# A change to a kernel

A Trainium2 kernel in raw Bass. Each change is traced through the code before it is run; then its result is given, and at the end why.

## The inputs

From the reference program:

~~~python
D_MODEL = 2048
BATCH = 1
SEQ = 256
DEPTH = 1
N_MIXERS = 2
GM_WIDTH = D_MODEL
GM_GROUPS = 8
GM_GROUP_DIM = GM_WIDTH // GM_GROUPS
GM_CHUNK = 128
NSA_HEAD_DIM = 128
NSA_HEADS = D_MODEL // NSA_HEAD_DIM
NSA_KV_HEADS = 4
NSA_GQA = NSA_HEADS // NSA_KV_HEADS
CMP_LEN = 32
CMP_STRIDE = 16
SEL_BLK = 64
SEL_TOPN = 16
SEL_LOCAL = 2
WINDOW = 512
Q_BLK = 128
FORCE = 1.0e4
NSA_Q_DIM = NSA_HEADS * NSA_HEAD_DIM
NSA_KV_DIM = NSA_KV_HEADS * NSA_HEAD_DIM
NSA_IN_DIM = NSA_Q_DIM + 6 * NSA_KV_DIM + 3 * NSA_HEADS
N_GROUPS = 4
EXP_PER_GROUP = 8
N_EXPERTS = N_GROUPS * EXP_PER_GROUP
TOP_K = 2
D_EXPERT = 512
MOE_BLK = 256
EPS = 1e-6
NEG = -1e30
kernel_name = "hybrid_gmlp_nsa_hmoe"
_drawn_inputs = setup_inputs
def setup_inputs(seed: int = 0) -> dict:
    key = jax.random.key(seed)
    keys = list(jax.random.split(key, 32))
    def nrm(shape, scale):
        return jax.random.normal(keys.pop(), shape, jnp.float32) * scale
    n_a = (DEPTH + N_MIXERS - 1) // N_MIXERS
    n_b = DEPTH // N_MIXERS
    Dh = NSA_HEAD_DIM
    return {
        "x": nrm((BATCH, SEQ, D_MODEL), 1.0),
        "norm_mix": 1.0 + nrm((DEPTH, D_MODEL), 0.02),
        "norm_ffn": 1.0 + nrm((DEPTH, D_MODEL), 0.02),
        "norm_final": 1.0 + nrm((D_MODEL,), 0.02),
        "a_w_in": nrm((n_a, D_MODEL, 2 * GM_WIDTH), D_MODEL ** -0.5),
        "a_ln_g": 1.0 + nrm((n_a, GM_WIDTH), 0.02),
        "a_ln_b": nrm((n_a, GM_WIDTH), 0.02),
        "a_w_s": nrm((n_a, GM_GROUPS, GM_CHUNK, GM_CHUNK), GM_CHUNK ** -0.5),
        "a_b_s": 1.0 + nrm((n_a, GM_GROUPS, GM_CHUNK), 0.02),
        "a_w_out": nrm((n_a, GM_WIDTH, D_MODEL), GM_WIDTH ** -0.5),
        "b_w_in": nrm((n_b, D_MODEL, NSA_IN_DIM), D_MODEL ** -0.5),
        "b_ck_pe": nrm((n_b, CMP_LEN, Dh), 0.1),
        "b_ck_w1": nrm((n_b, CMP_LEN * Dh, Dh), (CMP_LEN * Dh) ** -0.5),
        "b_ck_w2": nrm((n_b, Dh, Dh), Dh ** -0.5),
        "b_cv_pe": nrm((n_b, CMP_LEN, Dh), 0.1),
        "b_cv_w1": nrm((n_b, CMP_LEN * Dh, Dh), (CMP_LEN * Dh) ** -0.5),
        "b_cv_w2": nrm((n_b, Dh, Dh), Dh ** -0.5),
        "b_w_out": nrm((n_b, NSA_Q_DIM, D_MODEL), NSA_Q_DIM ** -0.5),
        "r_w_group": nrm((DEPTH, D_MODEL, N_GROUPS), D_MODEL ** -0.5),
        "r_b_group": nrm((DEPTH, N_GROUPS), 0.01),
        "r_w_exp": nrm((DEPTH, D_MODEL, N_EXPERTS), D_MODEL ** -0.5),
        "r_b_exp": nrm((DEPTH, N_EXPERTS), 0.01),
        "e_w_gate": nrm((DEPTH, N_EXPERTS, D_MODEL, D_EXPERT), D_MODEL ** -0.5),
        "e_w_up": nrm((DEPTH, N_EXPERTS, D_MODEL, D_EXPERT), D_MODEL ** -0.5),
        "e_w_down": nrm((DEPTH, N_EXPERTS, D_EXPERT, D_MODEL), D_EXPERT ** -0.5),
    }
def setup_inputs(seed=0):
    import zlib
    import numpy as np
    out = dict(_drawn_inputs(seed))
    spreads = {}
    factors = {'norm_final': 7.455,
     'a_ln_g': 20.812,
     'a_ln_b': 18.211,
     'a_b_s': 10.853,
     'r_b_group': 20.909,
     'r_b_exp': 16.46,
     'norm_ffn': 6.285}
    for name, (base, spread) in spreads.items():
        noise = np.random.default_rng([zlib.crc32(name.encode()), seed]).standard_normal(out[name].shape)
        drawn = base * np.exp(spread * noise) if base else spread * noise
        out[name] = jnp.asarray(drawn.astype(out[name].dtype))
    for name, factor in factors.items():
        out[name] = (out[name] * factor).astype(out[name].dtype)
    return out
~~~

## The kernel

This version passes the check below. Parts that the changes do not touch are left out, as marked.

~~~python
from contextlib import ExitStack
import concourse.bass as bass
from concourse import mybir
F32 = mybir.dt.float32
F32R = mybir.dt.float32r
I32 = mybir.dt.int32
BF16 = mybir.dt.bfloat16
ALU = mybir.AluOpType
ACT = mybir.ActivationFunctionType
AX_X = mybir.AxisListType.X
P = 128
EPS = 1e-6
CAP = 32
BIG = 1.0e30
def hybrid_layer(nc, x, norm_mix, norm_ffn, norm_final, w_in, ln_g, ln_b, w_s, b_s, w_out,
                 r_w_group, r_b_group, r_w_exp, r_b_exp, e_gate, e_up, e_down, out):
    _, T, D = x.shape
    NT = T // P
    KD = D // P
    NBLK = 512
    NB = D // NBLK
    GRP = w_s.shape[1]
    GD = D // GRP
    NGRP = r_w_group.shape[2]
    NEXP = r_w_exp.shape[2]
    EPG = NEXP // NGRP
    NR = NGRP + NEXP
    FE = e_gate.shape[3]
    FT = FE // P
    NC = 12
    KC = 4
    NDBL = 6
    HC = 8
    NQ = P // CAP
    MAXP = T // CAP
    assert (NT, KD, NB, FT, NQ, GD, NGRP * EPG) == (2, 16, 4, 4, 4, 256, NEXP)
    with ExitStack() as ctx:
        def sem(name):
            return ctx.enter_context(nc.semaphore(name))
        def sb(name, shape, dt=F32, stack=ctx):
            return stack.enter_context(nc.sbuf_tensor(name, shape, dt))
        ring = sb("ring", [P, NC, 2048])
        h = sb("h", [P, NT, D])
        v = sb("v", [P, NT, D])
        ident = sb("ident", [P, P])
        iota_cap = sb("iota_cap", [P, CAP])
        before = sb("before", [P, P], BF16)
        ones_bf = sb("ones_bf", [P, P], BF16)
        ones = sb("ones", [P, P])
        w_router = sb("w_router", [P, KD, NR])
        b_router = sb("b_router", [P, NR])
        col_rows = sb("col_rows", [2 * KD + GRP, P])
        cols_T = sb("cols_T", [P, 2 * KD + GRP])
        g_mix, g_ffn, bias_s = cols_T[:, 0:KD], cols_T[:, KD:2 * KD], cols_T[:, 2 * KD:2 * KD + GRP]
        v_stats = sb("v_stats", [P, NT, NB, 6])
        v_mean_var = sb("v_mean_var", [P, NT, 2])
        rows = sb("rows", [P, 12, NT])
        sumsq_h = sb("sumsq_h", [P, NT, NB])
        sumsq_o = sb("sumsq_o", [P, NT, NB])
        eps_col = sb("eps_col", [P, 1])
        iota_e = sb("iota_e", [P, NT, NEXP])
        mask = sb("mask", [P, NT, NEXP], BF16)
        rank_of = sb("rank_of", [P, NT, NEXP])
# ... lines 64 to 68 left out
        rstd_x, rms_x, ssq_x, rstd_v, std_v = (rows[:, i, :] for i in range(5))
        rstd_h, rms_h, ssq_h, rstd_o, rms_o, ssq_o = (rows[:, i, :] for i in range(5, 11))
        with ExitStack() as mixer:
            xT_hi = sb("xT_hi", [P, KD, T], F32R, mixer)
            xT_lo = sb("xT_lo", [P, KD, T], F32R, mixer)
            w_raw = sb("w_raw", [P, 4, 2, NBLK], F32, mixer)
            w_hi = sb("w_hi", [P, 2, 2, NBLK], F32R, mixer)
            w_lo = sb("w_lo", [P, 2, 2, NBLK], F32R, mixer)
            u = sb("u", [P, 2, NT, NBLK], F32, mixer)
            h_T = u[:, 0, :, :].rearrange("p a (b t) -> p (a b) t", t=T)
            square = u[:, 1, :, :]
        acc = sb("acc", [P, NT, D])
        late = sb("late", [P, 4, 2048])
        y = sb("y", [P, D])
        xeT = sb("xeT", [P, KC, NQ, CAP])
        gu = sb("gu", [P, 256])
        silu_g = sb("silu_g", [P, 2, 2 * CAP])
        hT = sb("hT", [P, 2, 2 * CAP])
        scatT = sb("scatT", [P, NT, P])
        scatT_x = sb("scatT_x", [CAP, NT, P])
        scat = sb("scat", [P, NT, P])
        scat_x = sb("scat_x", [P, NT, CAP])
        sel = sb("sel", [P, NT, CAP])
        iota_pass = sb("iota_pass", [P, CAP])
        with ExitStack() as router:
            lg = sb("lg", [P, NT, NR], F32, router)
            rt = sb("rt", [P, 12, NT, NEXP], F32, router)
            rc = sb("rc", [P, 8, NT], F32, router)
            rx = sb("rx", [P, 4, NEXP], F32, router)
        y_x = sb("y_x", [CAP, D])
        xe = w_router[:, :, :].rearrange("p k n -> p (k n)")[:, 0:NBLK]
        g_final = ring[:, 0, :]
        ws_raw = ring[:, 9, 0:GRP * P].rearrange("p (g s) -> p g s", g=GRP)
        ws_T = ring[:, 9, GRP * P:2 * GRP * P].rearrange("p (g s) -> p g s", g=GRP)
        g_ln, b_ln = ring[:, 10, :], ring[:, 11, :]
        bank = [ctx.enter_context(nc.psum_tensor(f"bank{i}", [P, NBLK], F32)) for i in range(8)]
        Z = [[bank[0], bank[1]], [bank[2], bank[3]]]
        X = bank[4:8]
        L = bank[6:8]
        R = bank[4]
        COUNTS = slice(128, 128 + NEXP)
        O = bank[0:4]
        XE, GU, TR, Y = bank[4], bank[5], bank[6], bank[7]
        x_in = [sem(f"x_in{q}") for q in range(NB)]
        raw_in = [sem(f"raw_in{s}") for s in range(4)]
        chunk_in = [sem(f"chunk_in{c}") for c in range(NC)]
        chunk_in_odd = [sem(f"chunk_in_odd{c}") for c in range(NDBL)]
        cols_in, cols_ps, cols_done = sem("cols_in"), sem("cols_ps"), sem("cols_done")
        ws_in, router_in, ln_in, final_in = sem("ws_in"), sem("router_in"), sem("ln_in"), sem("final_in")
        consts, ws_masked = sem("consts"), sem("ws_masked")
        xt_ps, xt_hi, xt_lo = sem("xt_ps"), sem("xt_hi"), sem("xt_lo")
        hi_done, lo_done, w_used = sem("hi_done"), sem("lo_done"), sem("w_used")
        v_ready, u_ready, y_done = sem("v_ready"), sem("u_ready"), sem("y_done")
        ln_step, ln_done, var_done, std_done = sem("ln_step"), sem("ln_done"), sem("var_done"), sem("std_done")
        wst_ps, wst_done = sem("wst_ps"), sem("wst_done")
        sv_ps, sv_done = sem("sv_ps"), sem("sv_done")
        yt_ps, yt_hi, yt_lo = sem("yt_ps"), sem("yt_hi"), sem("yt_lo")
        sumsq_x_done, rms_x_done, rstd_x_done = sem("sumsq_x_done"), sem("rms_x_done"), sem("rstd_x_done")
        h_done, sumsq_h_done = sem("h_done"), sem("sumsq_h_done")
        ht_ps, ht_act, ht_dve = sem("ht_ps"), sem("ht_act"), sem("ht_dve")
        router_w_ready, count_f_ready = sem("router_w_ready"), sem("count_f_ready")
        ssq_h_done, rms_h_done = sem("ssq_h_done"), sem("rms_h_done")
        logits_ps, mask_done, ranks_ps, exp_in, exp_done = (
            sem("logits_ps"), sem("mask_done"), sem("ranks_ps"), sem("exp_in"), sem("exp_done"))
        r_step, counts_ready, extra_ready, p_step = (
            sem("r_step"), sem("counts_ready"), sem("extra_ready"), sem("p_step"))
        acc_init, iota_moved = sem("acc_init"), sem("iota_moved")
        extras_over = sem("extras_over")
        chunk_used, no_more_passes = sem("chunk_used"), sem("no_more_passes")
        out_ready_act, acc_g_done = sem("out_ready_act"), sem("acc_g_done")
        ssq_o_done, ssq_o_sum, rms_o_done, rstd_o_done, out_ready, out_stored = (
            sem("ssq_o_done"), sem("ssq_o_sum"), sem("rms_o_done"), sem("rstd_o_done"), sem("out_ready"), sem("out_stored"))
        class PassSems:
            def __init__(self, s):
                self.sel = sem(f"sel_ready{s}")
                self.xe_ps = sem(f"xe_ps{s}")
                self.xe = sem(f"xe_ready{s}")
                self.xeT_ps = sem(f"xeT_ps{s}")
                self.xeT = sem(f"xeT_ready{s}")
                self.gu_ps = sem(f"gu_ps{s}")
                self.gu = sem(f"gu_ready{s}")
                self.tr_ps = sem(f"tr_ps{s}")
                self.silu = sem(f"silu_ready{s}")
                self.hT = sem(f"hT_ready{s}")
                self.y_ps = sem(f"y_ps{s}")
                self.y = sem(f"y_ready{s}")
                self.scat_ps = sem(f"scat_ps{s}")
                self.scatT = sem(f"scatT_ready{s}")
                self.scattered = sem(f"scattered{s}")
                self.o_free = sem(f"o_free{s}")
        first, extra = PassSems(""), PassSems("_x")
        def adds_done(n_scatters):
            return n_scatters * NT * NB + NB
        def w_in_half(col, hc):
            return w_in[0, hc * 2 * P:(hc + 1) * 2 * P, bass.ds(col, NBLK)].rearrange("(j p) n -> p j n", p=P)
        def w_out_half(col, hc):
            return w_out[0, hc * 2 * P:(hc + 1) * 2 * P, col:col + NBLK].rearrange("(j p) n -> p j n", p=P)
        def expert_chunk(e, c):
            if c < 8:
                w, k = (e_gate, e_up)[c % 2], c // 2
                return w[0, e, k * KC * P:(k + 1) * KC * P, :].rearrange("(j p) n -> p j n", p=P)
            return e_down[0, e, (c - 8) * P:(c - 7) * P, :]
        def slot_of(c, odd):
            if odd and c < NDBL:
                return v[:, c, :] if c < NT else late[:, c - NT, :]
            return ring[:, c, :]
        def load_chunk(sp, e, c, odd):
            dst = slot_of(c, odd)
            if c < 8:
                dst = dst.rearrange("p (j n) -> p j n", j=KC)
            sp.dma_start(dst, expert_chunk(e, c)).then_inc((chunk_in_odd if odd and c < NDBL else chunk_in)[c], 16)
        def wait_chunk(pe, c, g, q):
            if c >= NDBL:
                pe.wait_ge(chunk_in[c], 16 * (NQ * g + q + 1))
            else:
                pe.wait_ge((chunk_in, chunk_in_odd)[q % 2][c], 16 * (NQ // 2 * g + q // 2 + 1))
        def experts(eng, run_pass, scatter, after_extra, at_start=None, before_extra=None):
            with eng.Fori(0, NEXP // NQ) as g:
                for q in range(NQ):
                    e = NQ * g + q
                    count = eng.value_load(count_i[0:1, bass.ds(e, 1)], min_val=0, max_val=T)
                    if at_start is not None:
                        with eng.If(count <= CAP):
                            at_start()
                        with eng.Else():
                            eng.nop()
                    run_pass(first, e, q, e, g)
                    with eng.If(count > CAP):
                        eng.wait_ge(extra_ready, 1)
                        eng.wait_ge(first.y, e + 1)
                        eng.wait_ge(first.o_free, NT * NB * g + NB)
                        n_extra = eng.value_load(extra_i[0:1, bass.ds(e, 1)], min_val=1, max_val=MAXP - 1)
                        n_before = eng.value_load(extra_before_i[0:1, bass.ds(e, 1)], min_val=0,
                                                  max_val=T * 2 // CAP)
                        if before_extra is not None:
                            before_extra()
                        with eng.Fori(0, n_extra) as i:
                            run_pass(extra, n_before + i, q, e, g)
                            scatter(extra, n_before + i)
                        eng.wait_ge(extra.o_free, adds_done(n_before + n_extra))
                        after_extra()
                    with eng.Else():
                        eng.nop()
                scatter(first, g)
        block = ctx.enter_context(nc.Block())
        @block.sync
        def _(sp):
            def load_half(src, n, hc, fresh=False):
                if not fresh:
                    sp.wait_ge(lo_done, HC * n + hc - 3)
                sp.dma_start(w_raw[:, hc % 4, :, :], src).then_inc(raw_in[hc % 4], 16)
            for q in range(NB):
                cols = slice(q * NBLK, (q + 1) * NBLK)
                sp.dma_start(h[:, :, cols], x[0, :, cols].rearrange("(t p) d -> p t d", p=P)).then_inc(x_in[q], 16)
                load_half(w_in_half(D, q), 0, q, fresh=True)
            for n in range(2 * NB):
                col = D + n * NBLK if n < NB else (n - NB) * NBLK
                for hc in range(4 if n == 0 else 0, HC):
                    load_half(w_in_half(col, hc), n, hc)
                load_chunk(sp, 0, n, False)
            for n in range(NB):
                for hc in range(HC):
                    load_half(w_out_half(n * NBLK, hc), 2 * NB + n, hc)
                c = 2 * NB + n
                if c == 9:
                    sp.wait_ge(sv_ps, NT * GRP // 2)
                if c == 10:
                    sp.wait_ge(ln_done, NT * NB)
                load_chunk(sp, 0, c, False)
                if n in (1, 2):
                    if n == 1:
                        sp.wait_ge(yt_ps, KD // 2)
                    load_chunk(sp, 1, n - 1, True)
            def load_expert(e, odd):
                is_1 = isinstance(e, int)
                for c in range(NT if is_1 else 0, NC):
                    if c == 0:
                        sp.wait_ge(no_more_passes, e - 1)
                    if c == NDBL:
                        sp.wait_ge(no_more_passes, e)
                    if c < NDBL:
                        if not is_1:
                            sp.wait_ge(chunk_used, (NC - 3) * (e - 2) + c // 2 * 2 + 2)
                    elif c < 8:
                        sp.wait_ge(first.gu_ps, e)
                    elif c == NC - 1:
                        sp.wait_ge(first.y_ps, e)
                    else:
                        sp.wait_ge(chunk_used, (NC - 3) * (e - 1) + c - 1)
                    load_chunk(sp, e, c, odd)
            sp.wait_ge(w_used, 3 * NB * HC)
            load_expert(1, True)
            with sp.Fori(1, NEXP // 2) as m:
                load_expert(2 * m, False)
                load_expert(2 * m + 1, True)
            sp.dma_start(g_final, norm_final.rearrange("(a d) -> a d", a=1).partition_broadcast(P)
                         ).then_inc(final_in, 16)
            for t in range(NT):
                for j in range(2):
                    sp.wait_ge((out_ready, out_ready_act)[j], t + 1)
                    cols = slice(j * D // 2, (j + 1) * D // 2)
                    sp.dma_start(out[0, t * P:(t + 1) * P, cols], acc[:, t, cols]).then_inc(out_stored, 16)
            sp.wait_ge(out_stored, 16 * NT * 2)
        @block.gpsimd
        def _(pool):
            pool.memset(ones[:, :], 1.0).then_inc(p_step, 1)
            pool.memset(eps_col[:, :], EPS).then_inc(consts, 1)
            pool.wait_ge(p_step, 1)
            pool.affine_select(out=ident[:, :], in_=ones[:, :], compare_op=ALU.is_equal, fill=0.0, base=0,
                               pattern=[[-1, P]], channel_multiplier=1).then_inc(consts, 1)
            pool.dma_start(ws_raw, w_s[0].rearrange("g t s -> t g s")).then_inc(ws_in, 16)
            pool.dma_start(w_router[:, :, 0:NGRP], r_w_group[0].rearrange("(k p) n -> p k n", p=P)).then_inc(router_in, 16)
            pool.dma_start(w_router[:, :, NGRP:NR], r_w_exp[0].rearrange("(k p) n -> p k n", p=P)).then_inc(router_in, 16)
            pool.dma_start(b_router[:, 0:NGRP], r_b_group.partition_broadcast(P)).then_inc(router_in, 16)
            pool.dma_start(b_router[:, NGRP:NR], r_b_exp.partition_broadcast(P)).then_inc(router_in, 16)
            pool.dma_start(g_ln, ln_g.partition_broadcast(P)).then_inc(ln_in, 16)
            pool.dma_start(b_ln, ln_b.partition_broadcast(P)).then_inc(ln_in, 16)
            pool.affine_select(out=before[:, :], in_=ones[:, :], compare_op=ALU.is_gt, fill=0.0, base=0,
                               pattern=[[1, P]], channel_multiplier=-1).then_inc(consts, 1)
            pool.memset(ones_bf[:, :], 1.0).then_inc(consts, 1)
            pool.iota(iota_cap[:, :], pattern=[[1, CAP]], base=0, channel_multiplier=0,
                      allow_small_or_imprecise_dtypes=True).then_inc(consts, 1)
            pool.iota(iota_e[:, :, :], pattern=[[0, NT], [1, NEXP]], base=0, channel_multiplier=0,
                      allow_small_or_imprecise_dtypes=True).then_inc(consts, 1)
            pool.wait_ge(router_in, 16 * 4)
            pool.wait_ge(cols_done, 1)
# ... lines 295 to 301 left out
            for t in range(NT):
                pool.tensor_copy(acc[:, t, :], h[:, t, :]).then_inc(acc_init, 1)
            steps = [1]
            def then_step(ins):
                ins.then_inc(p_step, 1)
                steps[0] += 1
                pool.wait_ge(p_step, steps[0])
# ... lines 309 to 324 left out
        IDENT_READY, ALL_CONSTS = 2, 6
        @block.scalar
        def _(act):
# ... lines 328 to 332 left out
            act.wait_ge(cols_done, 1)
            def hi_half(n, hc, fresh=False):
                if not fresh:
                    act.wait_ge(w_used, HC * n + hc - 1)
                act.wait_ge(raw_in[hc % 4], 16 * (2 * n + hc // 4 + 1))
                act.copy(w_hi[:, hc % 2, :, :], w_raw[:, hc % 4, :, :]).then_inc(hi_done, 1)
            def gelu_block(n, parity, dst, done):
                act.wait_ge(w_used, HC * (n + 1))
                for t in range(NT):
                    act.activation(dst(t), Z[parity][t][:, :], ACT.Gelu_apprx_tanh,
                                   scale=rstd_x[:, t:t + 1]).then_inc(done, 1)
            def square_x(t):
                act.activation(v[:, t, :], h[:, t, :], ACT.Square, accum_out=ssq_x[:, t:t + 1]).then_inc(sumsq_x_done, 1)
            for hc in range(HC):
                for k in (2 * hc, 2 * hc + 1):
# ... lines 348 to 359 left out
            with act.Fori(0, NB // 2) as m:
                for i in range(2):
                    n = 2 * m + 1 + i
                    hi_half(n, 0)
                    hi_half(n, 1)
                    gelu_block(n - 1, i, lambda t: v[:, t, bass.ds((2 * m + i) * NBLK, NBLK)], v_ready)
                    for hc in range(2, HC):
                        hi_half(n, hc)
# ... lines 368 to 384 left out
            def bias_v(i):
                g, t = i // NT * 2, i % NT
                act.wait_ge(sv_ps, i + 1)
                for j in range(2):
                    r = act.activation(v[:, t, (g + j) * GD:(g + j + 1) * GD], X[i % 4][:, j * GD:(j + 1) * GD],
                                       ACT.Identity, bias=bias_s[:, g + j:g + j + 1])
                r.then_inc(sv_done, 1)
# ... lines 392 to 401 left out
            def yT_hi(i):
                act.wait_ge(w_used, HC * (2 * NB - 1) + i + 1)
                act.wait_ge(yt_ps, i + 1)
                act.copy(xT_hi[:, 2 * i:2 * i + 2, :], X[i % 4][:, :].rearrange("p (k t) -> p k t", k=2)
                         ).then_inc(yt_hi, 1)
# ... lines 407 to 420 left out
            def sumsq_block(b):
                for t in range(NT):
                    act.wait_ge(h_done, NT * b + t + 1)
                    act.activation(square[:, t, :], h[:, t, b * NBLK:(b + 1) * NBLK], ACT.Square,
                                   accum_out=sumsq_h[:, t, b:b + 1]).then_inc(sumsq_h_done, 1)
            def hT_first(b):
                act.wait_ge(ht_ps, 2 * b + 1)
                act.copy(h_T[:, 0:2, :], X[0][:, :].rearrange("p (k t) -> p k t", k=2)).then_inc(ht_act, 1)
# ... lines 429 to 440 left out
            act.activation(rows[:, 11, 0:1], eps_col[:, :], ACT.Exp)
            for i in range(2):
                act.wait_ge(exp_in, i + 1)
                src = (rt[:, 1, :, 0:NGRP], rc[:, 4, :])[i]
                act.activation((rt[:, 2, :, 0:NGRP], rc[:, 5, :])[i], src, ACT.Exp).then_inc(exp_done, 1)
            def run_pass(s, n, q, e, g):
                act.activation(rows[:, 11, 0:1], eps_col[:, :], ACT.Silu)
                act.wait_ge(s.xe_ps, n + 1)
                act.copy(xe, XE[:, :]).then_inc(s.xe, 1)
                act.wait_ge(s.gu_ps, n + 1)
                act.copy(gu[:, :], GU[:, 0:256]).then_inc(s.gu, 1)
                act.wait_ge(s.tr_ps, n + 1)
                act.activation(silu_g[:, :, :], TR[:, 0:256].rearrange("p (b c) -> p b c", b=2)[:, :, 0:2 * CAP],
                               ACT.Silu).then_inc(s.silu, 1)
                act.wait_ge(s.y_ps, n + 1)
                dst = y[q * CAP:(q + 1) * CAP, :] if s is first else y_x[:, :]
                for j in range(NB):
                    ins = act.copy(dst[:, j * NBLK:(j + 1) * NBLK], Y[j * CAP:(j + 1) * CAP, :])
                ins.then_inc(s.y, 1)
            def scatter(s, m):
                act.wait_ge(s.scat_ps, m + 1)
                if s is first:
                    act.copy(scatT[:, :, :], XE[:, 0:NT * P].rearrange("p (a t) -> p a t", a=NT)).then_inc(s.scatT, 1)
                else:
                    act.copy(scatT_x[:, :, :], XE[0:CAP, 0:NT * P].rearrange("p (a t) -> p a t", a=NT)
                             ).then_inc(s.scatT, 1)
            act.wait_ge(counts_ready, 1)
            experts(act, run_pass, scatter, after_extra=lambda: act.sem_inc(extras_over, 1))
            for t in range(NT):
                for j in range(NB):
                    act.wait_ge(first.o_free, adds_done(NEXP // NQ - 1) + NB * t + j + 1)
                    act.activation(ring[:, 1 + t, j * NBLK:(j + 1) * NBLK], acc[:, t, j * NBLK:(j + 1) * NBLK], ACT.Square,
                                   accum_out=sumsq_o[:, t, j:j + 1]).then_inc(ssq_o_done, 1)
                if t == 0:
                    act.activation(rows[:, 11, 0:1], eps_col[:, :], ACT.Sqrt)
            for t in range(NT):
                act.wait_ge(ssq_o_sum, t + 1)
                act.activation(rms_o[:, t:t + 1], ssq_o[:, t:t + 1], ACT.Sqrt, scale=1.0 / D,
                               bias=eps_col[:, :]).then_inc(rms_o_done, 1)
                act.wait_ge(rstd_o_done, t + 1)
                act.activation(acc[:, t, D // 2:D], h[:, t, D // 2:D], ACT.Copy, scale=rstd_o[:, t:t + 1]
                               ).then_inc(out_ready_act, 1)
        @block.vector
        def _(dve):
            dve.sem_inc(first.o_free, NB)
            dve.sem_inc(extra.o_free, NB)
            dve.wait_ge(cols_done, 1)
            def lo_half(n, hc):
                dve.wait_ge(hi_done, HC * n + hc + 1)
                dve.tensor_tensor(w_lo[:, hc % 2, :, :], w_raw[:, hc % 4, :, :],
                                  w_hi[:, hc % 2, :, :].bitcast(F32), ALU.subtract).then_inc(lo_done, 1)
            for hc in range(HC):
                for k in (2 * hc, 2 * hc + 1):
                    dve.wait_ge(xt_hi, k + 1)
                    dve.scalar_tensor_tensor(out=xT_lo[:, k, :], in0=X[k % 4][:, 0:T], scalar=g_mix[:, k:k + 1],
                                             in1=xT_hi[:, k, :].bitcast(F32), op0=ALU.mult, op1=ALU.subtract
                                             ).then_inc(xt_lo, 1)
                lo_half(0, hc)
            dve.wait_ge(rms_x_done, 1)
            dve.reciprocal(rstd_x, rms_x).then_inc(rstd_x_done, 1)
            with dve.Fori(1, NB + 1) as n:
                for hc in range(3):
                    lo_half(n, hc)
                for t in range(NT):
                    dve.wait_ge(v_ready, NT * n - NT + t + 1)
                    dve.bn_stats(v_stats[:, t, bass.ds(n - 1, 1), :], v[:, t, bass.ds((n - 1) * NBLK, NBLK)]
                                 ).then_inc(ln_step, 1)
                for hc in range(3, HC):
# ... lines 509 to 520 left out
            def norm_v(t, b):
                cols = slice(b * NBLK, (b + 1) * NBLK)
                dve.scalar_tensor_tensor(out=v[:, t, cols], in0=v[:, t, cols], scalar=v_mean_var[:, t, 0:1],
                                         in1=g_ln[:, cols], op0=ALU.subtract, op1=ALU.mult).then_inc(ln_step, 1)
                dve.wait_ge(ln_step, NT * NB + 2 + NB * t + b)
                dve.scalar_tensor_tensor(out=v[:, t, cols], in0=v[:, t, cols], scalar=rstd_v[:, t:t + 1],
                                         in1=b_ln[:, cols], op0=ALU.mult, op1=ALU.add).then_inc(ln_done, 1)
# ... lines 528 to 532 left out
            def gate_v(b):
                for t in range(NT):
                    dve.wait_ge(u_ready, NT * b + t + 1)
                    dve.wait_ge(sv_done, NT * (b + 1))
                    cols = slice(b * NBLK, (b + 1) * NBLK)
                    dve.tensor_tensor(v[:, t, cols], u[:, b % 2, t, :], v[:, t, cols], ALU.mult).then_inc(y_done, 1)
            n = NB + 2
# ... lines 540 to 543 left out
            def yT_lo(i):
                dve.wait_ge(yt_hi, i + 1)
                dve.tensor_tensor(xT_lo[:, 2 * i:2 * i + 2, :], X[i % 4][:, :].rearrange("p (k t) -> p k t", k=2),
                                  xT_hi[:, 2 * i:2 * i + 2, :].bitcast(F32), ALU.subtract).then_inc(yt_lo, 1)
# ... lines 548 to 561 left out
            def hT_second(b):
                dve.wait_ge(ht_ps, 2 * b + 2)
                dve.tensor_copy(h_T[:, 2:4, :], X[1][:, :].rearrange("p (k t) -> p k t", k=2)
                                ).then_inc(ht_dve, 1)
            def add_x(b):
                dve.wait_ge(w_used, HC * (2 * NB + b + 1))
                for t in range(NT):
                    cols = slice(b * NBLK, (b + 1) * NBLK)
                    dve.tensor_tensor(h[:, t, cols], Z[b % 2][t][:, :], h[:, t, cols], ALU.add).then_inc(h_done, 1)
            for b in range(NB - 1):
# ... lines 572 to 584 left out
            def then_step(ins):
                ins.then_inc(r_step, 1)
                steps[0] += 1
                dve.wait_ge(r_step, steps[0])
            def bc(ap, n):
                return ap.unsqueeze(2).to_broadcast([P, NT, n])
            def first_of(onehot, values, best, n, scratch):
                then_step(dve.tensor_tensor(scratch, values, bc(best, n), ALU.is_equal))
                then_step(dve.scalar_tensor_tensor(out=scratch, in0=scratch, scalar=-1000.0, in1=iota_e[:, :, 0:n],
                                                   op0=ALU.mult, op1=ALU.add))
                then_step(dve.tensor_reduce(rc[:, 7, :], scratch, AX_X, ALU.min))
                then_step(dve.tensor_tensor(onehot, scratch, bc(rc[:, 7, :], n), ALU.is_equal))
# ... lines 597 to 645 left out
            def run_pass(s, n, q, e, g):
# ... lines 647 to 652 left out
                for t in range(NT):
                    rank = rank_of[:, t, bass.ds(e, 1)]
                    dve.tensor_scalar(sel[:, t, :], iota[:, :], rank, rstd_h[:, t:t + 1], ALU.is_equal, ALU.mult)
                    dst = scat[:, t, q * CAP:(q + 1) * CAP] if s is first else scat_x[:, t, :]
                    ins = dve.tensor_scalar(dst, iota[:, :], rank, weight_of[:, t, bass.ds(e, 1)],
                                            ALU.is_equal, ALU.mult)
                ins.then_inc(s.sel, 1)
# ... lines 660 to 667 left out
            def scatter(s, m):
                for t in range(NT):
                    for j in range(NB):
                        dve.wait_ge(s.scattered, NT * NB * m + NB * t + j + 1)
                        cols = slice(j * NBLK, (j + 1) * NBLK)
                        dve.tensor_tensor(acc[:, t, cols], O[j][:, :], acc[:, t, cols], ALU.add).then_inc(s.o_free, 1)
            dve.wait_ge(acc_init, NT)
            def first_ranks():
                dve.tensor_copy(iota_pass[:, :], iota_cap[:, :])
                dve.drain()
            experts(dve, run_pass, scatter, after_extra=lambda: dve.sem_inc(extras_over, 1),
                    before_extra=first_ranks)
            dve.wait_ge(final_in, 16)
            dve.wait_ge(first.xe_ps, NEXP)
            for t in range(NT):
                for j in range(NB):
                    cols = slice(j * NBLK, (j + 1) * NBLK)
                    dve.wait_ge(first.o_free, adds_done(NEXP // NQ - 1) + NB * t + j + 1)
                    dve.tensor_tensor(h[:, t, cols], acc[:, t, cols], g_final[:, cols], ALU.mult).then_inc(acc_g_done, 1)
            for t in range(NT):
                dve.wait_ge(ssq_o_done, NB * (t + 1))
# ... lines 689 to 692 left out
                dve.wait_ge(rstd_o_done, t + 1)
                dve.tensor_scalar(acc[:, t, 0:D // 2], h[:, t, 0:D // 2], rstd_o[:, t:t + 1], None, ALU.mult
                                  ).then_inc(out_ready, 1)
        @block.tensor
        def _(pe):
# ... lines 698 to 701 left out
            def transpose_x(k):
                pe.wait_ge(x_in[k * P // NBLK], 16)
                if k >= 4:
                    pe.wait_ge(xt_lo, k - 3)
                for t in range(NT):
                    ins = pe.transpose(X[k % 4][:, t * P:(t + 1) * P], h[:, t, k * P:(k + 1) * P], ident[:, :])
                ins.then_inc(xt_ps, 1)
            def column_block(n, parity, ready=None, midway=None):
                for hc in range(HC):
                    pe.wait_ge(lo_done, HC * n + hc + 1)
                    for j in range(2):
                        k = 2 * hc + j
                        if ready is not None:
                            ready(k)
                        for t in range(NT):
                            toks = slice(t * P, (t + 1) * P)
                            for part, (a, b) in enumerate(((xT_hi, w_hi), (xT_hi, w_lo), (xT_lo, w_hi))):
                                ins = pe.matmul(Z[parity][t][:, :], a[:, k, toks], b[:, hc % 2, j, :],
                                                start=(k == 0 and part == 0), stop=(k == KD - 1 and part == 2))
                    ins.then_inc(w_used, 1)
                    if midway is not None:
                        midway(hc)
            for k in range(4):
                transpose_x(k)
            pe.wait_ge(cols_done, 1)
            def next_x(hc):
                for k in (2 * hc + 4, 2 * hc + 5):
                    if k < KD:
                        transpose_x(k)
# ... lines 731 to 742 left out
            def mix_v(i):
                g, t = i // NT * 2, i % NT
                if i == 0:
                    pe.wait_ge(wst_done, GRP // 2)
                    pe.wait_ge(ln_done, NT * NB)
                if i >= 4:
                    pe.wait_ge(sv_done, i - 3)
                for j in range(2):
                    ins = pe.matmul(X[i % 4][:, j * GD:(j + 1) * GD], ws_T[:, g + j, :],
                                    v[:, t, (g + j) * GD:(g + j + 1) * GD], start=True, stop=True)
                ins.then_inc(sv_ps, 1)
            pe.wait_ge(u_ready, NT)
            column_block(NB + 2, 0, midway=mix_v)
            def transpose_y(i):
                pe.wait_ge(y_done, NT * (i // 2 + 1))
                if i < 4:
                    pe.wait_ge(sv_done, NT * GRP // 2)
                else:
                    pe.wait_ge(yt_lo, i - 3)
                for j in range(2):
                    for t in range(NT):
                        ins = pe.transpose(X[i % 4][:, j * T + t * P:j * T + (t + 1) * P],
                                           v[:, t, (2 * i + j) * P:(2 * i + j + 1) * P], ident[:, :])
                ins.then_inc(yt_ps, 1)
            pe.wait_ge(u_ready, 2 * NT)
            column_block(NB + 3, 1, midway=lambda hc: transpose_y(hc) if hc < HC - 2 else None)
            def transpose_h(b):
                pe.wait_ge(h_done, NT * (b + 1))
# ... lines 771 to 781 left out
            def logits(b):
                if b == 0:
                    pe.wait_ge(router_w_ready, 1)
                pe.wait_ge(ht_act, b + 1)
                pe.wait_ge(ht_dve, b + 1)
                for t in range(NT):
                    for k in range(4 * b, 4 * b + 4):
                        ins = pe.matmul(L[t][:, 0:NR], h_T[:, k - 4 * b, t * P:(t + 1) * P], w_router[:, k, :],
                                        start=(k == 0), stop=(k == KD - 1))
                    if b == NB - 1:
                        ins.then_inc(logits_ps, 1)
            for b in range(NB):
                def midway(hc):
                    if b == 0 and hc in (1, 2):
                        transpose_y(HC - 2 + hc - 1)
                    if b and hc == 3:
                        transpose_h(b - 1)
                    if b and hc == 6:
                        logits(b - 1)
                if b < 2:
                    pe.wait_ge(u_ready, NT * (b + 3))
                else:
                    pe.wait_ge(h_done, NT * (b - 1))
                column_block(2 * NB + b, b % 2, (lambda k: pe.wait_ge(yt_lo, k // 2 + 1)) if b == 0 else None, midway)
            transpose_h(NB - 1)
            logits(NB - 1)
            pe.wait_ge(consts, ALL_CONSTS)
            pe.wait_ge(mask_done, 1)
            pe.matmul(R[:, 0:NEXP], before[:, :], mask[:, 0, :], start=True, stop=True)
            pe.matmul(R[:, NEXP:2 * NEXP], ones_bf[:, :], mask[:, 0, :], start=True, stop=False)
            pe.matmul(R[:, NEXP:2 * NEXP], before[:, :], mask[:, 1, :], start=False, stop=True)
            pe.matmul(R[:, COUNTS], ones_bf[:, :], mask[:, 0, :], start=True, stop=False)
            pe.matmul(R[:, COUNTS], ones_bf[:, :], mask[:, 1, :], start=False, stop=True).then_inc(ranks_ps, 1)
            def run_pass(s, n, q, e, g):
                is_first = s is first
                pe.wait_ge(s.sel, n + 1)
                for t in range(NT):
                    for j in range(NB):
                        ins = pe.matmul(XE[j * CAP:(j + 1) * CAP, :], sel[:, t, :],
                                        h[:, t, j * NBLK:(j + 1) * NBLK], start=(t == 0), stop=(t == NT - 1))
                ins.then_inc(s.xe_ps, 1)
                pe.wait_ge(s.xe, n + 1)
                for b in range(KC):
                    ins = pe.transpose(TR[:, b * P:(b + 1) * P], xe[:, b * P:(b + 1) * P], ident[:, :])
                ins.then_inc(s.xeT_ps, 1)
                pe.wait_ge(s.xeT, n + 1)
                for kc in range(FT):
                    if is_first:
                        wait_chunk(pe, 2 * kc, g, q)
                        wait_chunk(pe, 2 * kc + 1, g, q)
                    for kk in range(KC):
                        for c in range(NQ):
                            half = kk * FE + (c % 2) * 256
                            ins = pe.matmul(GU[c * CAP:(c + 1) * CAP, 0:256], xeT[:, kk, kc, :],
                                            slot_of(2 * kc + c // 2, q % 2)[:, half:half + 256],
                                            start=(kc == 0 and kk == 0), stop=(kc == FT - 1 and kk == KC - 1))
                    if is_first and kc < FT - 1:
                        ins.then_inc(chunk_used, 2)
                ins.then_inc(s.gu_ps, 1)
                if is_first and q == NQ - 1:
                    transpose_scat(first)
                pe.wait_ge(s.gu, n + 1)
                for b in range(2):
                    ins = pe.transpose(TR[:, b * P:(b + 1) * P], gu[:, b * P:(b + 1) * P], ident[:, :])
                ins.then_inc(s.tr_ps, 1)
                pe.wait_ge(s.hT, n + 1)
                for f in range(FT):
                    if is_first:
                        wait_chunk(pe, 8 + f, g, q)
                    for j in range(NB):
                        ins = pe.matmul(Y[j * CAP:(j + 1) * CAP, :], hT[:, f % 2, (f // 2) * CAP:(f // 2 + 1) * CAP],
                                        ring[:, 8 + f, j * NBLK:(j + 1) * NBLK], start=(f == 0), stop=(f == FT - 1))
                    if is_first and f < FT - 1:
                        ins.then_inc(chunk_used, 1)
                ins.then_inc(s.y_ps, 1)
                if not is_first:
                    transpose_scat(extra)
            def transpose_scat(s):
                for t in range(NT):
                    if s is first:
                        ins = pe.transpose(XE[:, t * P:(t + 1) * P], scat[:, t, :], ident[:, :])
                    else:
                        ins = pe.transpose(XE[0:CAP, t * P:(t + 1) * P], scat_x[:, t, :], ident[:, :])
                ins.then_inc(s.scat_ps, 1)
            def scatter(s, m):
                a, b = (scatT, y) if s is first else (scatT_x, y_x)
                pe.wait_ge(s.scatT, m + 1)
                pe.wait_ge(s.y, NQ * (m + 1) if s is first else m + 1)
                for t in range(NT):
                    for j in range(NB):
                        pe.wait_ge(s.o_free, NT * NB * m + NB * t + j + 1)
                        pe.matmul(O[j][:, :], a[:, t, :], b[:, j * NBLK:(j + 1) * NBLK],
                                  start=True, stop=True).then_inc(s.scattered, 1)
            pe.wait_ge(counts_ready, 1)
            experts(pe, run_pass, scatter, at_start=lambda: pe.sem_inc(no_more_passes, 1),
                    after_extra=lambda: pe.sem_inc(no_more_passes, 1))
_INS = ["x", "norm_mix", "norm_ffn", "norm_final", "a_w_in", "a_ln_g", "a_ln_b", "a_w_s", "a_b_s", "a_w_out",
        "r_w_group", "r_b_group", "r_w_exp", "r_b_exp", "e_w_gate", "e_w_up", "e_w_down"]
def kernel(**inputs):
    import numpy as _np
    import concourse.bacc as _bacc
    from concourse.bass_utils import run_bass_kernel_spmd as _run
    nc = _bacc.Bacc("TRN2", target_bir_lowering=False, num_devices=1)
    arrays, args = {}, []
    for name in _INS:
        a = _np.ascontiguousarray(inputs[name])
        arrays[f"in_{name}"] = a
        args.append(nc.dram_tensor(f"in_{name}", a.shape, mybir.dt.from_np(a.dtype), kind="ExternalInput").ap())
    out = nc.dram_tensor("out_h", inputs["x"].shape, F32, kind="ExternalOutput").ap()
    hybrid_layer(nc, *args, out)
    r = _run(nc, [arrays], core_ids=[0])
    return r.results[0]["out_h"]
~~~

## The check

Each version is built for the chip and then run in the instruction-level simulator with its race detector on. The run must end, and the outputs must be finite and agree with the reference within bounds. A version can fail by a data race, a semaphore race, a deadlock, NaN or inf, wrong values, a read of memory that it has not written, or a refusal by the build. The simulator fills memory that was never written with NaN and refuses most reads of bytes that still belong to an earlier tile.

## Change 1, to the kernel above

~~~diff
--- before.py
+++ after.py
@@ -29,7 +29,7 @@
     FT = FE // P
     NC = 12
     KC = 4
-    NDBL = 6
+    NSGL = 6
     HC = 8
     NQ = P // CAP
     MAXP = T // CAP
@@ -97,7 +97,7 @@
             rx = sb("rx", [P, 4, NEXP], F32, router)
         y_x = sb("y_x", [CAP, D])
         xe = w_router[:, :, :].rearrange("p k n -> p (k n)")[:, 0:NBLK]
-        g_final = ring[:, 0, :]
+        g_final = ring[:, NSGL, :]
         ws_raw = ring[:, 9, 0:GRP * P].rearrange("p (g s) -> p g s", g=GRP)
         ws_T = ring[:, 9, GRP * P:2 * GRP * P].rearrange("p (g s) -> p g s", g=GRP)
         g_ln, b_ln = ring[:, 10, :], ring[:, 11, :]
@@ -112,7 +112,7 @@
         x_in = [sem(f"x_in{q}") for q in range(NB)]
         raw_in = [sem(f"raw_in{s}") for s in range(4)]
         chunk_in = [sem(f"chunk_in{c}") for c in range(NC)]
-        chunk_in_odd = [sem(f"chunk_in_odd{c}") for c in range(NDBL)]
+        chunk_in_odd = {c: sem(f"chunk_in_odd{c}") for c in range(NSGL, NC)}
         cols_in, cols_ps, cols_done = sem("cols_in"), sem("cols_ps"), sem("cols_done")
         ws_in, router_in, ln_in, final_in = sem("ws_in"), sem("router_in"), sem("ln_in"), sem("final_in")
         consts, ws_masked = sem("consts"), sem("ws_masked")
@@ -169,16 +169,16 @@
                 return w[0, e, k * KC * P:(k + 1) * KC * P, :].rearrange("(j p) n -> p j n", p=P)
             return e_down[0, e, (c - 8) * P:(c - 7) * P, :]
         def slot_of(c, odd):
-            if odd and c < NDBL:
-                return v[:, c, :] if c < NT else late[:, c - NT, :]
+            if odd and c >= NSGL:
+                return v[:, c - NSGL, :] if c < NSGL + NT else late[:, c - NSGL - NT, :]
             return ring[:, c, :]
         def load_chunk(sp, e, c, odd):
             dst = slot_of(c, odd)
             if c < 8:
                 dst = dst.rearrange("p (j n) -> p j n", j=KC)
-            sp.dma_start(dst, expert_chunk(e, c)).then_inc((chunk_in_odd if odd and c < NDBL else chunk_in)[c], 16)
+            sp.dma_start(dst, expert_chunk(e, c)).then_inc((chunk_in_odd if odd and c >= NSGL else chunk_in)[c], 16)
         def wait_chunk(pe, c, g, q):
-            if c >= NDBL:
+            if c < NSGL:
                 pe.wait_ge(chunk_in[c], 16 * (NQ * g + q + 1))
             else:
                 pe.wait_ge((chunk_in, chunk_in_odd)[q % 2][c], 16 * (NQ // 2 * g + q // 2 + 1))
@@ -238,29 +238,20 @@
                 if n in (1, 2):
                     if n == 1:
                         sp.wait_ge(yt_ps, KD // 2)
-                    load_chunk(sp, 1, n - 1, True)
-            def load_expert(e, odd):
-                is_1 = isinstance(e, int)
-                for c in range(NT if is_1 else 0, NC):
+                    load_chunk(sp, 1, NSGL + n - 1, True)
+            def load_expert(e, odd, chunks):
+                for c in chunks:
                     if c == 0:
-                        sp.wait_ge(no_more_passes, e - 1)
-                    if c == NDBL:
                         sp.wait_ge(no_more_passes, e)
-                    if c < NDBL:
-                        if not is_1:
-                            sp.wait_ge(chunk_used, (NC - 3) * (e - 2) + c // 2 * 2 + 2)
-                    elif c < 8:
-                        sp.wait_ge(first.gu_ps, e)
-                    elif c == NC - 1:
-                        sp.wait_ge(first.y_ps, e)
-                    else:
-                        sp.wait_ge(chunk_used, (NC - 3) * (e - 1) + c - 1)
+                    if c < NSGL:
+                        sp.wait_ge(chunk_used, (NSGL // 2) * (e - 1) + c // 2 + 1)
                     load_chunk(sp, e, c, odd)
             sp.wait_ge(w_used, 3 * NB * HC)
-            load_expert(1, True)
+            load_expert(1, True, range(NSGL + NT, NC))
+            load_expert(1, True, range(NSGL))
             with sp.Fori(1, NEXP // 2) as m:
-                load_expert(2 * m, False)
-                load_expert(2 * m + 1, True)
+                load_expert(2 * m, False, range(NC))
+                load_expert(2 * m + 1, True, range(NC))
             sp.dma_start(g_final, norm_final.rearrange("(a d) -> a d", a=1).partition_broadcast(P)
                          ).then_inc(final_in, 16)
             for t in range(NT):
@@ -469,7 +460,7 @@
             for t in range(NT):
                 for j in range(NB):
                     act.wait_ge(first.o_free, adds_done(NEXP // NQ - 1) + NB * t + j + 1)
-                    act.activation(ring[:, 1 + t, j * NBLK:(j + 1) * NBLK], acc[:, t, j * NBLK:(j + 1) * NBLK], ACT.Square,
+                    act.activation(ring[:, NSGL + 1 + t, j * NBLK:(j + 1) * NBLK], acc[:, t, j * NBLK:(j + 1) * NBLK], ACT.Square,
                                    accum_out=sumsq_o[:, t, j:j + 1]).then_inc(ssq_o_done, 1)
                 if t == 0:
                     act.activation(rows[:, 11, 0:1], eps_col[:, :], ACT.Sqrt)
@@ -835,8 +826,8 @@
                             ins = pe.matmul(GU[c * CAP:(c + 1) * CAP, 0:256], xeT[:, kk, kc, :],
                                             slot_of(2 * kc + c // 2, q % 2)[:, half:half + 256],
                                             start=(kc == 0 and kk == 0), stop=(kc == FT - 1 and kk == KC - 1))
-                    if is_first and kc < FT - 1:
-                        ins.then_inc(chunk_used, 2)
+                    if is_first and kc < NSGL // 2:
+                        ins.then_inc(chunk_used, 1)
                 ins.then_inc(s.gu_ps, 1)
                 if is_first and q == NQ - 1:
                     transpose_scat(first)
@@ -850,9 +841,7 @@
                         wait_chunk(pe, 8 + f, g, q)
                     for j in range(NB):
                         ins = pe.matmul(Y[j * CAP:(j + 1) * CAP, :], hT[:, f % 2, (f // 2) * CAP:(f // 2 + 1) * CAP],
-                                        ring[:, 8 + f, j * NBLK:(j + 1) * NBLK], start=(f == 0), stop=(f == FT - 1))
-                    if is_first and f < FT - 1:
-                        ins.then_inc(chunk_used, 1)
+                                        slot_of(8 + f, q % 2)[:, j * NBLK:(j + 1) * NBLK], start=(f == 0), stop=(f == FT - 1))
                 ins.then_inc(s.y_ps, 1)
                 if not is_first:
                     transpose_scat(extra)
~~~

### Trace

1. The hunks, in order.
   - `NDBL = 6` becomes `NSGL = 6`.
   - `g_final` moves from `ring[:, 0, :]` to `ring[:, 6, :]`.
   - `chunk_in_odd` becomes a dict over c = 6..11.
   - `slot_of`, `load_chunk` and `wait_chunk` now double chunks 6..11 (even experts in ring 6..11, odd in v and late) and keep chunks 0..5 single in ring 0..5.
   - The early preload of expert 1 takes chunks 6 and 7.
   - `load_expert` has new waits, a `chunks` argument and a new order for expert 1. The `gu_ps` and `y_ps` waits go.
   - The ScalarE square scratch moves to ring 7 and 8.
   - `chunk_used` steps by 1 after kc = 0, 1, 2.
   - The down matmuls read `slot_of(8 + f, q % 2)`, and their increments go.

2. Slot arithmetic. For odd experts, c = 6, 7 give `v[:, 0]` and `v[:, 1]`, since `c < NSGL + NT` = 8. c = 8..11 give `late[:, 0]` to `late[:, 3]`. All rows are 2048 wide, as before. Gate and up at kc = 3 read `slot_of(6 + c // 2, ...)`, which is slot 6 or 7. Down reads 8..11 with the same parity. The load uses `odd` and the consumer uses `q % 2`. With e = 4g + q the parities agree. Extra passes receive the same q, so they read the same slots.

3. Do the early writes into v and late hit live data? `load_chunk(sp, 1, NSGL + n - 1, True)` writes v[0] at n = 1 after `sp.wait_ge(yt_ps, KD // 2)`, i.e. 8, which is all eight transposes that read v. v[1] follows at n = 2. late[0..3] is written after `w_used` reaches 96, when every column block has consumed the mixer buffers under it. Those blocks waited on `lo_done`, hence on the w_raw readers too. Both are covered.

4. Arrival counts. For c < 6, each expert loads chunk c once on `chunk_in[c]`, and the wait is 16(e + 1): 16 for expert 0, 272 for expert 16, 512 for expert 31. For c ≥ 6, even experts wait 16(2g + q//2 + 1): 16 for 0, 32 for 2, 256 for 30. Odd experts get the same numbers on the odd semaphores. Could a later load fill an earlier wait? Expert e + 2's chunk 6 is issued after `chunk_used` has shown expert e + 1's kc = 2. In PE order that lies behind every chunk wait of expert e, so the increments stay apart.

5. `chunk_used` counts. The kc = 0, 1, 2 matmuls add one each, 3 per expert. kc = 3 carries only `gu_ps`. The load wait is `(NSGL // 2) * (e - 1) + c // 2 + 1`. For e = 1 that is 1, 1, 2, 2, 3, 3. For e = 16 it is 46 to 48. For e = 31 it is 91 to 93. Each value means expert e - 1 has finished reading chunk c in its first pass. The increments are on matmuls, and the Trainium skill's TensorE page says matmuls complete in program order, so ring 0..5 is free of first-pass reads.

6. Extra passes of expert e - 1 reread ring 0..5. Chunk 0 waits `no_more_passes >= e`. An expert with more than CAP tokens increments it only in `after_extra`, behind `eng.wait_ge(extra.o_free, ...)`, so its extra matmuls are complete. An expert with `count <= CAP` increments it in `at_start`, before its first pass, so this wait proves nothing about that pass. `chunk_used` has to cover it, and for chunks 0..5 it does.

7. Chunks 6..11 of expert e have no wait of their own. Their buffers were last read by expert e - 2. Chunk 5's wait reached 3e, showing expert e - 1's kc = 2 complete, which follows all of expert e - 2 including its extras. The reuse is ordered. For expert 1, late chunks go first and ring 0..5 follow, with the values of step 5. ring 6..11 is first rewritten by expert 2, behind `chunk_used` 6.

8. Can the loader and PE wait for each other? Expert e's load of chunk c < 6 needs expert e - 1's gate/up work and possibly its extras. Those need only expert e - 1's chunks, all issued earlier on SP. Expert e's kc = 3 and down work need chunks 6..11, issued without further waits. No cycle appears.

9. The last load is `sp.dma_start(g_final, ...)`, placed directly after the loop with no wait in between. It now writes ring 6. Who read ring 6 last? Expert 31 is odd and takes chunk 6 from v[0]. Expert 30 is even and takes it from ring 6, at kc = 3, through `slot_of(2 * kc + c // 2, q % 2)` with q = 2 and c = 0, 1.

10. What has SP waited for by then? In the last trip m = 15, `load_expert(31, ...)` waits `no_more_passes >= 31` and `chunk_used` up to 93. Expert 30's increments take the count from 90 to 91, 92 and 93 at kc = 0, 1, 2. So 93 shows kc = 2 complete, while kc = 3, which reads ring 6, may not have started. Chunks 6..11 of expert 31 are then issued unconditionally, and `g_final` right behind them. The one-expert slack of step 7 is absent here: it covers readers from expert 29, and this reader is expert 30.

11. Could another wait close it? The removed waits on `first.gu_ps` and `first.y_ps` at e = 31 covered expert 30's later reads, and none remains before the store. The `no_more_passes` wait helps only if expert 30 exceeds 32 tokens. Otherwise the `at_start` increment comes before its pass. With 512 assignments over 32 experts the mean is 16, so the unguarded case is likely. DMAs issued earlier on SP order nothing: the Trainium skill's DMA page makes the completion semaphore the ordering a kernel author has, and SP does not wait for expert 31's chunks before issuing `g_final`. `final_in` orders only the VectorE reader afterwards.

12. The square scratch in ring 7 and 8 is written after `first.o_free` passes its final scatter counts. All expert matmuls, expert 30's included, precede those scatters. That move is covered.

13. Weighing: slot mapping, counts, expert reuse and deadlock all close. The remaining fault is the `g_final` DMA write into ring 6 against expert 30's kc = 3 matmul reads, unordered whenever expert 30 fits in one pass. If the write lands early, gate/up values would be wrong too, but a race detector meets the unordered pair first. A data race is forecast, with leftover doubt over expert 30's count.

Verdict before the run: it fails with a data race (chance of passing: 7 in 100).

### Result

The version failed with a data race.

~~~text
RaceCondition: Single-core race (core 0)
WRITE(ring) without proper synchronization with prior op WRITE(ring) that updates chunk_in6 to 256, but this WRITE only waited on chunk_in6 >= 240. Both are SDMA packets (numbered per (queue, engine) ring, over the whole run, in the order their producers registered them): prior is packets on HWDGE queue of SP (qSPDynamicHW) engines 0,1,2,3,4,5,6,7,8,9,10,11,12,13,14,15 (#466 on engine 0); current is packets on HWDGE queue of SP (qSPDynamicHW) engines 0,1,2,3,4,5,6,7,8,9,10,11,12,13,14,15 (#484 on engine 0): same ring (engine 0), but no packet from #466 up to (not including) #484 carries DMB or [cut]
Prior Instruction I-325 :  SP DMACopy out=[dt.float32@ring_set+12288:[[24576, 128], [512, 4], [1, 512]], R64[SP_bcreg0_lo:SP_bcreg0_hi]] in=[dt.float32@in_e_w_gate_set:R[SP_tmp_323][[512, 128], [65536, 4], [1, 512]], R64[SP_bcreg0_lo:SP_bcreg0_hi]] queue=qSPDynamicHW mode=Copy oob_is_err=True cce_op=AluOpType.bypass single_packet=False ant_dge_precooked=True  update:S[chunk_in6]+=16
Current Instruction I-378 :  SP DMACopy out=[dt.float32@ring_set+12288:[[24576, 128], [1, 2048]]] in=[dt.float32@in_norm_final_set:[[0, 128], [1, 2048]]] queue=qSPDynamicHW mode=Copy oob_is_err=True cce_op=AluOpType.bypass single_packet=False ant_dge_precooked=True  update:S[final_in]+=16
~~~

## Trying a fix

Steps 9 to 11 found it. The prior I-325 is expert 30's chunk 6 load, raising `chunk_in6` to 256; the current I-378 is the `g_final` write, knowing only 240 (expert 28). Offset 12288 is `ring` slot 6. The ring sentence is cut.

~~~diff
--- before.py
+++ after.py
@@ -253,4 +253,5 @@
                 load_expert(2 * m, False, range(NC))
                 load_expert(2 * m + 1, True, range(NC))
+            sp.wait_ge(first.gu_ps, NEXP - 1)
             sp.dma_start(g_final, norm_final.rearrange("(a d) -> a d", a=1).partition_broadcast(P)
                          ).then_inc(final_in, 16)
~~~

`first.gu_ps` reaches 31 at expert 30's last gate/up matmul, which lies behind PE's wait for `chunk_in6` at 256. That orders both the landing and the first-pass reads; the earlier `no_more_passes >= 31` covers extra passes. Every chunk of expert 30 is issued by then, so no cycle arises, and expert 31's increment to 32 follows the counted ones. Other slot reuse recounts as ordered; a fault resting on left-out lines is the remaining risk. Chance of passing: 90 in 100.

The patched version passed the check.

The pass confirms that the one added wait closes the reported pair, and no second fault showed; the patched version was not run on a chip. The patch cures the fault. It keeps every line of the change and gives up only the freedom to issue `g_final` before expert 30's last gate/up matmul. The wait stands outside the expert loop, whose loads keep their order. No other printed place needs the same mend.

## Why change 1 failed

The rule is in the message and in the Trainium skill's DMA page: a shared queue does not order two DMAs' writes. The issuing engine has to have seen the earlier load arrive and its readers finish. Before the change, `g_final` lay in ring 0, and expert 31's loads waited for `gu_ps` and `y_ps` at 31.

A chip gives no guarantee either. Expert 31's six unconditional loads are issued ahead of the `g_final` DMA, but they do not order it. The failing version was not run on a chip, so how often the data would be damaged there is not known.

The trace in hindsight. Steps 9 to 11 decided it, and they hold: the `g_final` write into ring 6, `chunk_used` 93 stopping at expert 30's kc = 2, and no later wait. The missing order is the reported one, but the trace named only the reading partner.

Step 13 is too narrow in "The remaining fault is the `g_final` DMA write into ring 6 against expert 30's kc = 3 matmul reads": expert 30's own chunk 6 load is a second unordered partner and the one reported. Step 11 came near it but spoke of expert 31's chunks, which for c = 6 go to v.

The 240 settles step 13's doubt: had expert 30 exceeded 32 tokens, `no_more_passes` 31 would have implied 256. The patched version's pass agrees, since its single wait covers both partners.

To carry over. When double buffering removes per-chunk waits and another DMA reuses a slot after the loop, check that its issuing engine has seen both the last load into that slot arrive and its last read finish; the slack of one expert inside the loop does not extend to that DMA.
